# A change to a kernel

A Trainium2 kernel in Tile for eight cores. Each change is traced through the code before it is run; then its result is given, and at the end why.

## The inputs

From the reference program:

~~~python
D_MODEL = 1024
BATCH = 1
SEQ = 1024
DEPTH = 1
A_W = D_MODEL // 2
CONV_A = 31
B_W = D_MODEL // 2
CONV_B = 3
C_HEADS = 8
C_HEAD_DIM = 64
C_W = C_HEADS * C_HEAD_DIM
Q_BLOCK = 128
M_HEADS = 4
M_HEAD_DIM = 64
M_W = M_HEADS * M_HEAD_DIM
MEM_LEN = 256
N_BRANCH = 4
ALPHA = (2.0 * DEPTH) ** 0.25
BETA = (8.0 * DEPTH) ** -0.25
LN_EPS = 1e-5
SPLITS = (
    2 * A_W, A_W,
    B_W, B_W, B_W, B_W,
    C_W, C_W, C_W, C_HEADS, C_W,
    M_W, M_W,
    N_BRANCH * D_MODEL,
)
IN_COLS = sum(SPLITS)
SPLIT_CUTS = tuple(int(c) for c in np.cumsum(SPLITS)[:-1])
kernel_name = 'hybrid_gated_conformer_shortconv_fox_memxattn'
_drawn_inputs = setup_float32
def setup_float32(seed: int = 0) -> dict:
    key = jax.random.key(0)
    ks = jax.random.split(key, 20)
    f32 = jnp.float32
    nrm = lambda k, shape, scale: jax.random.normal(k, shape, f32) * scale
    return {
        'x': nrm(ks[0], (BATCH, SEQ, D_MODEL), 1.0),
        'mem': nrm(ks[1], (BATCH, MEM_LEN, D_MODEL), 1.0),
        'w_in': nrm(ks[2], (DEPTH, D_MODEL, IN_COLS), D_MODEL ** -0.5),
        'b_forget': jax.random.uniform(ks[3], (DEPTH, C_HEADS), f32, 1.0, 5.0),
        'conv_a_w': nrm(ks[4], (DEPTH, CONV_A, A_W), CONV_A ** -0.5),
        'conv_a_b': nrm(ks[5], (DEPTH, A_W), 0.02),
        'ln_a_g': 1.0 + nrm(ks[6], (DEPTH, A_W), 0.05),
        'ln_a_b': nrm(ks[7], (DEPTH, A_W), 0.02),
        'conv_b_w': nrm(ks[8], (DEPTH, CONV_B, B_W), CONV_B ** -0.5),
        'w_kv_mem': nrm(ks[9], (DEPTH, D_MODEL, 2 * M_W), D_MODEL ** -0.5),
        'mem_ln_g': 1.0 + nrm(ks[10], (D_MODEL,), 0.05),
        'mem_ln_b': nrm(ks[11], (D_MODEL,), 0.02),
        'p_a': nrm(ks[12], (DEPTH, A_W, D_MODEL), BETA * A_W ** -0.5),
        'p_b': nrm(ks[13], (DEPTH, B_W, D_MODEL), BETA * B_W ** -0.5),
        'p_c': nrm(ks[14], (DEPTH, C_W, D_MODEL), BETA * C_W ** -0.5),
        'p_m': nrm(ks[15], (DEPTH, M_W, D_MODEL), BETA * M_W ** -0.5),
        'w_out': nrm(ks[16], (DEPTH, D_MODEL, D_MODEL), BETA * D_MODEL ** -0.5),
        'ln_g': 1.0 + nrm(ks[17], (DEPTH, D_MODEL), 0.05),
        'ln_b': nrm(ks[18], (DEPTH, D_MODEL), 0.02),
    }
def setup_float32(seed=0):
    import zlib
    import numpy as np
    out = dict(_drawn_inputs(seed))
    spreads = {}
    factors = {'mem': 5.878,
     'b_forget': 188.16,
     'conv_a_b': 64.0,
     'ln_a_g': 200.0,
     'ln_a_b': 200.0,
     'w_kv_mem': 5.636,
     'mem_ln_g': 8.0,
     'mem_ln_b': 22.44,
     'p_m': 5.514,
     'ln_b': 2.909,
     'conv_a_w': 2.865,
     'conv_b_w': 8.0,
     'p_b': 8.0,
     'p_c': 64.0}
    for name, (base, spread) in spreads.items():
        noise = np.random.default_rng([zlib.crc32(name.encode()), seed]).standard_normal(out[name].shape)
        drawn = base * np.exp(spread * noise) if base else spread * noise
        out[name] = __import__('jax').numpy.asarray(drawn.astype(out[name].dtype))
    for name, factor in factors.items():
        out[name] = (out[name] * factor).astype(out[name].dtype)
    return out
def setup_inputs():
    return {k: jnp.asarray(v).astype(jnp.bfloat16) for k, v in setup_float32(0).items()}
~~~

## The kernel

This version passes the check below. Parts that the changes do not touch are left out, as marked.

~~~python
import concourse.bass as bass
from concourse import mybir
BF = mybir.dt.bfloat16
F32 = mybir.dt.float32
ALU = mybir.AluOpType
ACT = mybir.ActivationFunctionType
AX = mybir.AxisListType
ds = bass.ds
GROUPS = [list(range(8))]
ALPHA = 2.0 ** 0.25
EPS = 1e-5
O_AU, O_AV, O_AG = 0, 512, 1024
O_BH, O_BB, O_BC, O_BG = 1536, 2048, 2560, 3072
O_Q, O_K, O_V, O_F, O_CG = 3584, 4096, 4608, 5120, 5128
O_MQ, O_MG, O_G = 5640, 5896, 6152
def input_shard_spec():
    return {}
def kernel(tc, ins, outs):
    nc = tc.nc
    x = ins["x"][0]
    mem = ins["mem"][0]
    w_in = ins["w_in"][0].rearrange("(k p) c -> p k c", p=128)
    out = outs[0][0]
    cp = tc.sbuf_pool(name="const", bufs=1)
    rp = tc.sbuf_pool(name="roll", bufs=2)
    p1 = tc.psum_pool(name="p1", bufs=4)
    p2 = tc.psum_pool(name="p2", bufs=2)
    bp = tc.sbuf_pool(name="big", bufs=9)
    ORD = {mybir.EngineType.PE, mybir.EngineType.SP, mybir.EngineType.DVE, mybir.EngineType.Activation}
    with cp as cp, rp as rp, p1 as p1, p2 as p2, bp as bp, tc.manual_schedule(engines=ORD):
        T = lambda shape, dt, name: cp.tile(shape, dt, name=name)
        def big(shape):
            return bp.tile(shape, BF, name="wbig")
        def ps1(dt=F32):
# ... lines 35 to 97 stand in the diff
                                base=0, pattern=[[-1, 128]], channel_multiplier=1)
        maskn = T([128, 128], BF, "maskn")
        nc.gpsimd.memset(maskn[:], 0.0)
        nc.gpsimd.affine_select(out=maskn[:], in_=maskn[:], compare_op=ALU.is_ge, fill=-1e30,
                                base=0, pattern=[[-1, 128]], channel_multiplier=1)
        triu = T([128, 128], F32, "triu")
# ... lines 104 to 106 left out
        onesf = T([128, 128], F32, "onesf")
        nc.gpsimd.memset(onesf[:], 1.0)
        nhalf = T([128, 1], F32, "nhalf")
        nc.gpsimd.memset(nhalf[:], -0.5)
        onesb = T([128, 128], BF, "onesb")
        nc.gpsimd.memset(onesb[:], 1.0)
        rev32 = T([32, 32], BF, "rev32")
        nc.gpsimd.memset(rev32[:], 0.0)
        nc.gpsimd.affine_select(out=rev32[:], in_=rev32[:], compare_op=ALU.not_equal, fill=1.0,
                                base=-31, pattern=[[1, 32]], channel_multiplier=1)
        rev4 = T([4, 4], BF, "rev4")
# ... lines 118 to 129 stand in the diff
        nc.gpsimd.memset(rawb[:], 0.0)
        nc.gpsimd.dma_start(out=rawa[1:32, 0:64], in_=ins["conv_a_w"][0][:, ds(gc64, 64)])
        nc.gpsimd.dma_start(out=rawa[0:31, 64:128], in_=ins["conv_a_w"][0][:, ds(gc64, 64)])
        nc.gpsimd.dma_start(out=rawb[1:4, 0:64], in_=ins["conv_b_w"][0][:, ds(gc64, 64)])
        nc.gpsimd.dma_start(out=rawb[0:3, 64:128], in_=ins["conv_b_w"][0][:, ds(gc64, 64)])
        cab16 = T([128, 1], BF, "cab16")
        for h in range(2):
            nc.gpsimd.dma_start(
                out=cab16[64 * h:64 * h + 64, :],
                in_=ins["conv_a_b"][0, ds(gc64, 64)].rearrange("(c o) -> c o", o=1),
            )
        lag16 = T([128, 4], BF, "lag16")
# ... lines 142 to 159 stand in the diff
        def transpose8(dst, src):
            pt = ps1(BF)
            for k in range(8):
                nc.tensor.transpose(pt[:, k * 128:(k + 1) * 128], src[:, k * 128:(k + 1) * 128], ident[:])
            evac(dst, pt[:].rearrange("p (k r) -> p k r", k=8))
        def proj(w, h):
            ps = ps1()
            for k in range(8):
                nc.tensor.matmul(ps[:], lhsT=w[:, k, :], rhs=xT[:, k, h * 512:(h + 1) * 512],
                                 start=(k == 0), stop=(k == 7))
            return ps
        xT = T([128, 8, 1024], BF, "xT")
        qa = T([67, 1024], BF, "qa")
# ... lines 173 to 179 stand in the diff
            nc.scalar.mul(out=qa[0:64, sl], in_=ps[0:64, :], mul=0.125)
            nc.vector.tensor_copy(out=ka[0:64, sl], in_=ps[64:128, :])
        def f_vf(g):
            ps = ps1()
            for i4 in range(4):
                i = g * 4 + i4
                for k in range(8):
# ... lines 187 to 213 stand in the diff
            val = T([128, nl], BF, name + "v")
            nc.vector.tensor_scalar(out=val[:], in0=ps[:, 0:nl], scalar1=scale, scalar2=None, op0=ALU.mult)
            wt = T([128, nl, 64], BF, name)
            nc.gpsimd.tensor_tensor(
                out=wt[:],
                in0=val[:].unsqueeze(2).to_broadcast([128, nl, 64]),
                in1=e64[:].unsqueeze(1).to_broadcast([128, nl, 64]),
                op=ALU.mult,
            )
# ... lines 223 to 242 stand in the diff
            nc.scalar.activation(out=sg[:], in_=ps[64:128, :], func=ACT.Tanh, scale=0.5)
            for ph in range(2):
                nc.vector.scalar_tensor_tensor(
                    out=ha[64 * ph:64 * ph + 64, 16 + h * 256:16 + h * 256 + 256],
                    in0=sg[:].rearrange("p (t f) -> p t f", f=2)[:, :, ph],
                    scalar=1.0,
                    in1=ps[0:64, :].rearrange("p (t f) -> p t f", f=2)[:, :, ph],
                    op0=ALU.add, op1=ALU.mult)
        send_a = T([64, 8, 2, 128], BF, "send_a")
        send_b = T([64, 8, 2, 128], BF, "send_b")
        gc = T([64, 1024], BF, "gc")
        def f_cg(h):
            ps = proj(w_cg, h)
            th = rp.tile([128, 512], BF, name="th")
            nc.scalar.activation(out=th[:], in_=ps[:], func=ACT.Tanh, scale=0.5)
            nc.vector.scalar_tensor_tensor(out=gc[:, h * 512:(h + 1) * 512], in0=th[0:64, :], scalar=1.0,
                                           in1=ps[0:64, :], op0=ALU.add, op1=ALU.mult)
            nc.vector.scalar_tensor_tensor(
                out=send_a[:, h * 4:h * 4 + 4, 1, :],
                in0=th[64:128, :].rearrange("p (s r) -> p s r", r=128), scalar=1.0,
                in1=ps[64:128, :].rearrange("p (s r) -> p s r", r=128), op0=ALU.add, op1=ALU.mult)
        cva = {}
        def f_conva(part):
# ... lines 266 to 271 left out
            if part == 1:
                for ph in range(2):
                    nc.scalar.activation(
                        out=send_a[:, :, 0, :].rearrange("p s (t f) -> p s t f", f=2)[:, :, :, ph],
                        in_=psa[64 * ph:64 * ph + 64, :].rearrange("p (s t) -> p s t", s=8),
                        func=ACT.Identity, bias=cab[64 * ph:64 * ph + 64, :])
        recv_a = T([128, 4, 256], BF, "recv_a")
        recv_b = T([128, 4, 256], BF, "recv_b")
        def exchange(recv, send, stream):
            with tc.collective(replica_groups=GROUPS, shared_outs=[recv[:]], sems=1, stream=stream) as cc:
                inc = cc.remote_dma_broadcast_einops(
# ... lines 283 to 291 stand in the diff
            bcb = rp.tile([128, 512], BF, name="bcb")
            nc.scalar.copy(out=bcb[:], in_=pA[:])
            bst[h] = bcb
        def f_b2(h):
            bcb = bst[h]
            pB = proj(w_b2, h)
# ... lines 298 to 308 left out
        def f_convb():
            psb = ps1()
            for s in range(2):
                nc.tensor.matmul(psb[:], lhsT=wcb[:, 2 * s:2 * s + 2, :].rearrange("p f c -> p (f c)"),
                                 rhs=hb[:, 16 - s:16 - s + 512], start=(s == 0), stop=(s == 1))
            for ph in range(2):
                nc.vector.tensor_tensor(
# ... lines 316 to 341 stand in the diff
                nc.vector.bn_stats(out=st[:, h, :], in_=src[:, h * 512:(h + 1) * 512])
            nc.vector.bn_aggr(out=mv[:], in_=st[:])
# ... lines 344 to 378 stand in the diff
            for k in range(8):
# ... lines 380 to 391 stand in the diff
            n = (i + 1) * 128
            ps = ps2()
            for c0 in range(0, n, 512):
                c1 = min(n, c0 + 512)
                nc.tensor.matmul(ps[:, c0:c1], lhsT=qa[:, i * 128:(i + 1) * 128], rhs=ka[:, c0:c1],
                                 start=True, stop=(c1 < n))
            nc.tensor.matmul(ps[:, n - 128:n], lhsT=ident[:], rhs=maskn[:], start=False, stop=True)
            nm = rp.tile([128, 1], F32, name="nm", bufs=4)
# ... lines 400 to 406 left out
        def att_t(i):
            n = (i + 1) * 128
            pb = PB[i][0]
            pt = ps1(BF)
# ... lines 411 to 415 left out
        def att_v(i):
            pbt, rs = PT[i], PB[i][1]
            po = ps1()
# ... lines 419 to 422 left out
        def f_zc():
            pt = ps1(BF)
            for i in range(8):
                nc.tensor.transpose(pt[0:64, i * 128:(i + 1) * 128], oN[:, i, :], ident[:])
            nc.vector.tensor_tensor(out=send_b[:, :, 1, :], in0=pt[0:64, :].rearrange("p (s r) -> p s r", r=128),
                                    in1=gc[:].rearrange("p (s r) -> p s r", r=128), op=ALU.mult)
        gt = T([128, 4, 1024], BF, "gt")
        def f_g(i):
            n, h, w = w_g[i]
            ps = ps1()
# ... lines 433 to 590 stand in the diff
~~~

## The check

Each version is built for the chip and then run in the instruction-level simulator with its race detector on. The run must end, and the outputs must be finite and agree with the reference within bounds. A version can fail by a data race, a semaphore race, a deadlock, NaN or inf, wrong values, a read of memory that it has not written, or a refusal by the build. The simulator fills memory that was never written with NaN and refuses most reads of bytes that still belong to an earlier tile. Tile gives a tile its slot at its first write; tiles of one tag take their slots in the order in which the code first writes them, while other ready work may be reordered; a deadlock over slots is found when the kernel is built. The race detector takes semaphore waits and drains, with what follows from them, as order. Queue order serves between TensorE's matmuls and transposes, except in the row-tile case below; on another engine it does not order a compute instruction's write after an earlier compute instruction's read, whatever the distance. It also counts as data races, when nothing orders them, two engines on one PSUM bank and 32-partition quadrant, reads included; two matmuls from different row tiles of one tiling mode into one bank and quadrant; and two Pool instructions in which different Q7 cores both read or both write the same 16 partitions, the cores being counted from each operand's start partition. A wait on an engine's compute instruction covers its earlier compute instructions. Most reads of SBUF or PSUM bytes last written under another tensor's name are refused, padding included.

## Change 1, to the kernel above

~~~diff
--- before.py
+++ after.py
@@ -35,63 +35,6 @@
             return p1.tile([128, 512 if dt == F32 else 1024], dt, name="bank")
         def ps2():
             return p2.tile([128, 1024], F32, name="bank2")
-        xr = []
-        def load_x(lo, hi, srcap):
-            for i in range(lo, hi):
-                t = rp.tile([128, 1024], BF, name="xr", bufs=8)
-                nc.sync.dma_start(out=t[:], in_=srcap[i * 128:(i + 1) * 128, :])
-                xr.append(t)
-        def wpair(name, o1, o2):
-            t = T([128, 8, 128], BF, name)
-            nc.sync.dma_start(out=t[:, :, 0:64], in_=w_in[:, :, ds(c64 + o1, 64)])
-            nc.sync.dma_start(out=t[:, :, 64:128], in_=w_in[:, :, ds(c64 + o2, 64)])
-            return t
-        load_x(0, 4, x)
-        pid = nc.sync.partition_id()
-        c64 = pid * 64
-        w_qk = wpair("w_qk", O_Q, O_K)
-        w_vf = T([128, 8, 65], BF, "w_vf")
-        nc.sync.dma_start(out=w_vf[:, :, 0:64], in_=w_in[:, :, ds(c64 + O_V, 64)])
-        nc.sync.dma_start(out=w_vf[:, :, 64:65], in_=w_in[:, :, ds(pid + O_F, 1)])
-        load_x(4, 8, x)
-        w_a = wpair("w_a", O_AU, O_AV)
-        w_cg = wpair("w_cg", O_CG, O_AG)
-        w_b1 = wpair("w_b1", O_BC, O_BB)
-        w_b2 = wpair("w_b2", O_BH, O_BG)
-        xo = T([128, 1024], BF, "xo")
-        nc.sync.dma_start(out=xo[:], in_=x[ds(pid * 128, 128), :])
-        load_x(0, 2, mem)
-        memr = xr[8:]
-        w_kv = big([128, 8, 512])
-        nc.sync.dma_start(out=w_kv[:], in_=ins["w_kv_mem"][0].rearrange("(k p) c -> p k c", p=128))
-        mgb = T([128, 1024], BF, "mgb")
-        mbb = T([128, 1024], BF, "mbb")
-        nc.sync.dma_start(out=mgb[:], in_=ins["mem_ln_g"][:].unsqueeze(0).to_broadcast([128, 1024]))
-        nc.sync.dma_start(out=mbb[:], in_=ins["mem_ln_b"][:].unsqueeze(0).to_broadcast([128, 1024]))
-        w_m = big([128, 8, 512])
-        nc.sync.dma_start(out=w_m[:], in_=w_in[:, :, O_MQ:O_MQ + 512])
-        w_g = []
-        for n in (3, 1, 0, 2):
-            for h in range(2):
-                t = big([128, 8, 512])
-                o = O_G + n * 1024 + h * 512
-                nc.sync.dma_start(out=t[:], in_=w_in[:, :, o:o + 512])
-                w_g.append((n, h, t))
-        pw = {}
-        for nm, kt in (("p_m", 2), ("p_b", 4), ("p_a", 4), ("p_c", 4)):
-            pw[nm] = big([128, kt, 1024])
-            pat = "(k p) d -> p k d" if nm == "p_m" else "(p k) d -> p k d"
-            nc.sync.dma_start(out=pw[nm][:], in_=ins[nm][0].rearrange(pat, k=kt))
-        w_o = [big([128, 4, 1024]) for _ in range(2)]
-        for h in range(2):
-            nc.sync.dma_start(
-                out=w_o[h][:],
-                in_=ins["w_out"][0].rearrange("(k p) d -> p k d", p=128)[:, 4 * h:4 * h + 4, :],
-            )
-        lng = T([128, 1024], BF, "w_qk")
-        lnb = T([128, 1024], BF, "w_a")
-        nc.sync.dma_start(out=lng[:], in_=ins["ln_g"][0:1, :].to_broadcast([128, 1024]))
-        nc.sync.dma_start(out=lnb[:], in_=ins["ln_b"][0:1, :].to_broadcast([128, 1024]))
         ident = T([128, 128], BF, "ident")
         nc.gpsimd.memset(ident[:], 0.0)
         nc.gpsimd.affine_select(out=ident[:], in_=ident[:], compare_op=ALU.not_equal, fill=1.0,
@@ -118,12 +61,31 @@
         nc.gpsimd.memset(rev4[:], 0.0)
         nc.gpsimd.affine_select(out=rev4[:], in_=rev4[:], compare_op=ALU.not_equal, fill=1.0,
                                 base=-3, pattern=[[1, 4]], channel_multiplier=1)
+        xr = []
+        def load_x(i, srcap, eng):
+            t = rp.tile([128, 1024], BF, name="xr", bufs=8)
+            eng.dma_start(out=t[:], in_=srcap[i * 128:(i + 1) * 128, :])
+            xr.append(t)
+        def wpair(name, o1, o2):
+            t = T([128, 8, 128], BF, name)
+            nc.sync.dma_start(out=t[:, :, 0:64], in_=w_in[:, :, ds(c64 + o1, 64)])
+            nc.sync.dma_start(out=t[:, :, 64:128], in_=w_in[:, :, ds(c64 + o2, 64)])
+            return t
+        for i in range(4):
+            load_x(i, x, nc.scalar if i % 2 else nc.sync)
+        pid = nc.sync.partition_id()
+        c64 = pid * 64
+        apid = nc.scalar.partition_id()
         gpid = nc.gpsimd.partition_id()
         gc64 = gpid * 64
+        w_qk = wpair("w_qk", O_Q, O_K)
+        for i in range(4, 8):
+            load_x(i, x, nc.sync)
+        w_vf = T([128, 8, 65], BF, "w_vf")
+        nc.sync.dma_start(out=w_vf[:, :, 0:64], in_=w_in[:, :, ds(c64 + O_V, 64)])
+        nc.sync.dma_start(out=w_vf[:, :, 64:65], in_=w_in[:, :, ds(pid + O_F, 1)])
         bfg = T([128, 1], BF, "bfg")
-        nc.gpsimd.dma_start(
-            out=bfg[:], in_=ins["b_forget"][:, ds(gpid, 1)].to_broadcast([128, 1])
-        )
+        nc.scalar.dma_start(out=bfg[:], in_=ins["b_forget"][:, ds(apid, 1)].to_broadcast([128, 1]))
         rawa = T([32, 128], BF, "rawa")
         rawb = T([4, 128], BF, "rawb")
         nc.gpsimd.memset(rawa[:], 0.0)
@@ -142,18 +104,58 @@
         lab16 = T([128, 4], BF, "lab16")
         nc.gpsimd.dma_start(out=lag16[:], in_=ins["ln_a_g"][0].rearrange("(p k) -> p k", k=4))
         nc.gpsimd.dma_start(out=lab16[:], in_=ins["ln_a_b"][0].rearrange("(p k) -> p k", k=4))
+        w_a = wpair("w_a", O_AU, O_AV)
+        w_cg = wpair("w_cg", O_CG, O_AG)
+        load_x(0, mem, nc.sync)
+        load_x(1, mem, nc.sync)
+        memr = xr[8:]
+        xo = T([128, 1024], BF, "xo")
+        nc.sync.dma_start(out=xo[:], in_=x[ds(pid * 128, 128), :])
+        w_b1 = wpair("w_b1", O_BC, O_BB)
+        w_b2 = wpair("w_b2", O_BH, O_BG)
+        mgb = T([128, 1024], BF, "mgb")
+        mbb = T([128, 1024], BF, "mbb")
+        nc.sync.dma_start(out=mgb[:], in_=ins["mem_ln_g"][:].unsqueeze(0).to_broadcast([128, 1024]))
+        nc.sync.dma_start(out=mbb[:], in_=ins["mem_ln_b"][:].unsqueeze(0).to_broadcast([128, 1024]))
+        w_kv = T([128, 8, 64], BF, "w_kv")
+        nc.sync.dma_start(
+            out=w_kv[:], in_=ins["w_kv_mem"][0].rearrange("(k p) c -> p k c", p=128)[:, :, ds(c64, 64)])
+        w_m = big([128, 8, 512])
+        nc.sync.dma_start(out=w_m[:], in_=w_in[:, :, O_MQ:O_MQ + 512])
+        w_g = []
+        for n in (3, 1, 0, 2):
+            for h in range(2):
+                t = big([128, 8, 512])
+                o = O_G + n * 1024 + h * 512
+                nc.sync.dma_start(out=t[:], in_=w_in[:, :, o:o + 512])
+                w_g.append((n, h, t))
+        pw = {}
+        for nm, kt in (("p_m", 2), ("p_b", 4), ("p_a", 4), ("p_c", 4)):
+            pw[nm] = big([128, kt, 1024])
+            pat = "(k p) d -> p k d" if nm == "p_m" else "(p k) d -> p k d"
+            nc.sync.dma_start(out=pw[nm][:], in_=ins[nm][0].rearrange(pat, k=kt))
+        w_o = [big([128, 4, 1024]) for _ in range(2)]
+        for h in range(2):
+            nc.sync.dma_start(
+                out=w_o[h][:],
+                in_=ins["w_out"][0].rearrange("(k p) d -> p k d", p=128)[:, 4 * h:4 * h + 4, :],
+            )
+        lng = T([128, 1024], BF, "w_qk")
+        lnb = T([128, 1024], BF, "w_a")
+        nc.sync.dma_start(out=lng[:], in_=ins["ln_g"][0:1, :].to_broadcast([128, 1024]))
+        nc.sync.dma_start(out=lnb[:], in_=ins["ln_b"][0:1, :].to_broadcast([128, 1024]))
         wz = T([128, 512], BF, "pm")
         nc.vector.memset(wz[:], 0.0)
-        lnw = T([128, 1], F32, "lnw")
-        nc.vector.memset(lnw[:], 1.0)
-        nc.scalar.activation(out=lnw[:], in_=lnw[:], func=ACT.Ln)
+        spw = T([128, 1], F32, "spw")
+        nc.vector.memset(spw[:], 0.0)
+        nc.scalar.activation(out=spw[:], in_=spw[:], func=ACT.Softplus)
         pw0 = ps2()
         for _ in range(8):
             nc.tensor.matmul(pw0[:, 0:512], lhsT=wz[:, 0:128], rhs=wz[:], start=True, stop=True)
         flip = [0]
         def evac(out_, in_):
             flip[0] += 1
-            if flip[0] % 5 in (1, 3, 0):
+            if flip[0] % 3 != 2:
                 nc.vector.tensor_copy(out=out_, in_=in_)
             else:
                 nc.scalar.copy(out=out_, in_=in_)
@@ -173,7 +175,8 @@
         ka = T([67, 1024], BF, "ka")
         nc.gpsimd.memset(qa[64:67, :], 1.0)
         v = T([128, 8, 64], BF, "v")
-        ft = T([128, 8], F32, "ft")
+        sp = T([128, 8], F32, "sp")
+        nbf = T([128, 1], F32, "nbf")
         def f_qk(h):
             ps = proj(w_qk, h)
             sl = slice(h * 512, (h + 1) * 512)
@@ -187,27 +190,20 @@
                     nc.tensor.matmul(ps[:, i4 * 65:i4 * 65 + 65], lhsT=xT[:, k, i * 128:(i + 1) * 128],
                                      rhs=w_vf[:, k, :], start=(k == 0), stop=(k == 7))
             pv = ps[:, 0:260].rearrange("p (i c) -> p i c", c=65)
-            nc.vector.tensor_scalar(out=ft[:, g * 4:g * 4 + 4], in0=pv[:, :, 64], scalar1=bff[:],
-                                    scalar2=None, op0=ALU.add)
+            nc.scalar.activation(out=sp[:, g * 4:g * 4 + 4], in_=pv[:, :, 64], func=ACT.Softplus,
+                                 scale=-1.0, bias=nbf[:])
             nc.vector.tensor_copy(out=v[:, g * 4:g * 4 + 4, :], in_=pv[:, :, 0:64])
         for i in range(4):
             transpose8(xT[:, :, i * 128:(i + 1) * 128], xr[i])
         f_qk(0)
+        nc.vector.tensor_scalar(out=nbf[:], in0=bfg[:], scalar1=-1.0, scalar2=None, op0=ALU.mult)
+        for i in range(4, 8):
+            transpose8(xT[:, :, i * 128:(i + 1) * 128], xr[i])
+        f_vf(0)
+        f_vf(1)
+        f_qk(1)
         e64 = T([128, 64], BF, "e64")
         nc.vector.tensor_tensor(out=e64[:], in0=ident[:, 0:64], in1=ident[:, 64:128], op=ALU.add)
-        cab = T([128, 1], F32, "cab")
-        nc.vector.tensor_copy(out=cab[:], in_=cab16[:])
-        bff = T([128, 1], F32, "bff")
-        nc.vector.tensor_copy(out=bff[:], in_=bfg[:])
-        lag = T([128, 4], F32, "lag")
-        nc.vector.tensor_scalar(out=lag[:], in0=lag16[:], scalar1=0.5, scalar2=None, op0=ALU.mult)
-        lab = T([128, 4], F32, "lab")
-        nc.vector.tensor_scalar(out=lab[:], in0=lab16[:], scalar1=0.5, scalar2=None, op0=ALU.mult)
-        f_vf(0)
-        for i in range(4, 8):
-            transpose8(xT[:, :, i * 128:(i + 1) * 128], xr[i])
-        f_vf(1)
-        f_qk(1)
         def conv_weights(raw, rev, nl, scale, name):
             ps = ps1()
             nc.tensor.matmul(ps[:, 0:nl], lhsT=raw[:], rhs=rev[:], start=True, stop=True)
@@ -223,20 +219,12 @@
             return wt
         wca = conv_weights(rawa, rev32, 32, 0.5, "wca")
         wcb = conv_weights(rawb, rev4, 4, 1.0, "wcb")
-        na = T([128, 8], F32, "na")
-        nc.vector.scalar_tensor_tensor(out=na[:], in0=ft[:], scalar=-1.0, in1=ft[:], op0=ALU.mult, op1=ALU.min)
-        ef = T([128, 8], F32, "ef")
-        nc.scalar.activation(out=ef[:], in_=na[:], func=ACT.Exp)
-        l1 = T([128, 8], F32, "l1")
-        nc.scalar.activation(out=l1[:], in_=ef[:], func=ACT.Ln, bias=1.0)
-        lf = T([128, 8], F32, "lf")
-        nc.vector.scalar_tensor_tensor(out=lf[:], in0=ft[:], scalar=0.0, in1=l1[:], op0=ALU.min, op1=ALU.subtract)
-        ex = T([128, 9], F32, "ex")
-        nc.vector.memset(ex[:, 0:1], 0.0)
-        nc.vector.tensor_tensor_scan(out=ex[:, 1:9], data0=onesf[:, 0:8], data1=lf[:], initial=0.0,
-                                     op0=ALU.mult, op1=ALU.add)
         ha = T([128, 16 + 512], BF, "ha")
+        hb = T([128, 16 + 512], BF, "hb")
         nc.gpsimd.memset(ha[:, 0:16], 0.0)
+        nc.gpsimd.memset(hb[:, 0:16], 0.0)
+        wca = conv_weights(rawa, rev32, 32, 0.5, "wca")
+        wcb = conv_weights(rawb, rev4, 4, 1.0, "wcb")
         def f_a(h):
             ps = proj(w_a, h)
             sg = rp.tile([64, 512], BF, name="sg")
@@ -283,9 +271,7 @@
                     recv[:], send[:].rearrange("p s t r -> p (s t r)"), remote_sem=cc.sems[0],
                     rearrange="R (c k) (S f) -> S (R c) k f", sizes={"k": 4})
                 cc.wait_inc(cc.sems[0], inc, acquire=[recv[:]])
-        hb = T([128, 16 + 512], BF, "hb")
         gb = T([128, 512], BF, "gb")
-        nc.gpsimd.memset(hb[:, 0:16], 0.0)
         bst = {}
         def f_b1(h):
             pA = proj(w_b1, h)
@@ -316,26 +302,6 @@
                     out=send_b[:, :, 0, :].rearrange("p s (t f) -> p s t f", f=2)[:, :, :, ph],
                     in0=psb[64 * ph:64 * ph + 64, :].rearrange("p (s t) -> p s t", s=8),
                     in1=gb[64 * ph:64 * ph + 64, :].rearrange("p (s t) -> p s t", s=8), op=ALU.mult)
-        xTo = T([128, 8, 128], BF, "xTo")
-        f_a(0)
-        pc = ps1()
-        nc.tensor.matmul(pc[:, 0:8], lhsT=triu[:], rhs=lf[:], start=True, stop=False)
-        nc.tensor.matmul(pc[:, 0:8], lhsT=onesf[:], rhs=ex[:, 0:8], start=False, stop=True)
-        hml = T([128, 8, 3], BF, "hml")
-        r1 = T([128, 8], F32, "r1")
-        r2 = T([128, 8], F32, "r2")
-        nc.vector.tensor_scalar(out=r1[:], in0=pc[:, 0:8], scalar1=-1.0, scalar2=None, op0=ALU.mult)
-        nc.vector.tensor_copy(out=hml[:, :, 0], in_=r1[:])
-        nc.vector.tensor_tensor(out=r2[:], in0=r1[:], in1=hml[:, :, 0], op=ALU.subtract)
-        nc.vector.tensor_copy(out=hml[:, :, 1], in_=r2[:])
-        nc.vector.tensor_tensor(out=r1[:], in0=r2[:], in1=hml[:, :, 1], op=ALU.subtract)
-        nc.vector.tensor_copy(out=hml[:, :, 2], in_=r1[:])
-        f_a(1)
-        pr = ps2()
-        for j in range(8):
-            nc.tensor.matmul(pr[0:3, j * 128:(j + 1) * 128], lhsT=hml[:, j, :], rhs=ident[:], start=True, stop=True)
-        nc.vector.tensor_copy(out=ka[64:67, :], in_=pr[0:3, :])
-        transpose8(xTo[:], xo)
         def layer_norm_stats(src, mv):
             st = rp.tile([128, 2, 6], F32, name="bnst")
             for h in range(2):
@@ -344,35 +310,45 @@
             nc.vector.tensor_scalar(out=mv[:, 1:2], in0=mv[:, 1:2], scalar1=EPS, scalar2=None, op0=ALU.add)
             nc.gpsimd.tensor_tensor(out=mv[:, 1:2], in0=mv[:, 1:2], in1=nhalf[:], op=ALU.pow)
         mnT = T([128, 8, 256], BF, "mnT")
-        mns = []
-        def mem_ln(t):
-            mv = rp.tile([128, 2], F32, name="mv")
+        mns, mvs = [], []
+        def mem_stats(t):
+            mv = rp.tile([128, 2], F32, name="mvm")
             layer_norm_stats(memr[t], mv)
+            mvs.append(mv)
+        def mem_apply(t):
             mf = rp.tile([128, 1024], F32, name="mf", bufs=1)
             mn = rp.tile([128, 1024], BF, name="mn", bufs=2)
-            nc.vector.tensor_scalar(out=mf[:], in0=memr[t][:], scalar1=mv[:, 0:1], scalar2=mv[:, 1:2],
+            nc.gpsimd.tensor_scalar(out=mf[:], in0=memr[t][:], scalar1=mvs[t][:, 0:1], scalar2=mvs[t][:, 1:2],
                                     op0=ALU.subtract, op1=ALU.mult)
             nc.gpsimd.tensor_tensor(out=mf[:], in0=mf[:], in1=mgb[:], op=ALU.mult)
             nc.gpsimd.tensor_tensor(out=mn[:], in0=mf[:], in1=mbb[:], op=ALU.add)
             mns.append(mn)
-        mkT = T([128, 2, 256], F32, "mkT")
-        mvv = T([128, 2, 256], BF, "mvv")
-        def f_mnt():
+        def f_mnt(t):
+            transpose8(mnT[:, :, t * 128:(t + 1) * 128], mns[t])
+        send_k = T([64, 256], F32, "w_vf")
+        send_v = T([128, 128], BF, "send_v")
+        recv_v = T([128, 8, 128], BF, "recv_v")
+        kvs = []
+        def f_kv():
+            ps = ps1()
+            for k in range(8):
+                nc.tensor.matmul(ps[0:64, 0:256], lhsT=w_kv[:, k, :], rhs=mnT[:, k, :],
+                                 start=(k == 0), stop=(k == 7))
+            nc.scalar.copy(out=send_k[:], in_=ps[0:64, 0:256])
+            ps = ps1()
             for t in range(2):
-                transpose8(mnT[:, :, t * 128:(t + 1) * 128], mns[t])
-        def f_mk(j):
-            ps = ps1()
-            for k in range(8):
-                nc.tensor.matmul(ps[:, 0:256], lhsT=w_kv[:, k, j * 128:(j + 1) * 128], rhs=mnT[:, k, :],
-                                 start=(k == 0), stop=(k == 7))
-            nc.scalar.copy(out=mkT[:, j, :], in_=ps[:, 0:256])
-        def f_mv(t):
-            ps = ps1()
-            for k in range(8):
-                nc.tensor.matmul(ps[:, 0:256], lhsT=mnT[:, k, t * 128:(t + 1) * 128], rhs=w_kv[:, k, 256:512],
-                                 start=(k == 0), stop=(k == 7))
-            nc.scalar.copy(out=mvv[:, t, :], in_=ps[:, 0:256])
-        mq = T([128, 2, 128], F32, "mq")
+                for k in range(8):
+                    nc.tensor.matmul(ps[:, t * 64:t * 64 + 64], lhsT=mnT[:, k, t * 128:(t + 1) * 128],
+                                     rhs=w_kv[:, k, :], start=(k == 0), stop=(k == 7))
+            nc.scalar.copy(out=send_v[:], in_=ps[:, 0:128])
+            recv_k = cp.tile([64, 8, 256], F32, name="xT")
+            kvs.append(recv_k)
+            with tc.collective(replica_groups=GROUPS, shared_outs=[recv_k[:], recv_v[:]], sems=2, stream="kv") as cc:
+                i1 = cc.remote_dma_broadcast_einops(recv_k[:], send_k[:], remote_sem=cc.sems[0], repeat="R p f -> S p R f")
+                i2 = cc.remote_dma_broadcast_einops(recv_v[:], send_v[:], remote_sem=cc.sems[1], repeat="R p f -> S p R f")
+                cc.wait_inc(cc.sems[0], i1, acquire=[recv_k[:]])
+                cc.wait_inc(cc.sems[1], i2, acquire=[recv_v[:]])
+        mq = T([64, 4, 128], F32, "mq")
         mgt = T([128, 2, 128], BF, "mgt")
         def f_mq(j):
             ps = ps1()
@@ -380,12 +356,49 @@
                 nc.tensor.matmul(ps[:, 0:128], lhsT=w_m[:, k, j * 128:(j + 1) * 128], rhs=xTo[:, k, :],
                                  start=(k == 0), stop=(k == 7))
             if j < 2:
-                nc.scalar.mul(out=mq[:, j, :], in_=ps[:, 0:128], mul=0.125)
+                for hh in range(2):
+                    nc.scalar.mul(out=mq[:, 2 * j + hh, :], in_=ps[64 * hh:64 * hh + 64, 0:128], mul=0.125)
             else:
                 th = rp.tile([128, 128], BF, name="thm")
                 nc.scalar.activation(out=th[:], in_=ps[:, 0:128], func=ACT.Tanh, scale=0.5)
                 nc.vector.scalar_tensor_tensor(out=mgt[:, j - 2, :], in0=th[:], scalar=1.0, in1=ps[:, 0:128],
                                                op0=ALU.add, op1=ALU.mult)
+        pm = T([128, 4, 256], BF, "pm")
+        sm4 = T([128, 4], F32, "sm4")
+        rm4 = T([128, 4], F32, "rm4")
+        mx = T([128, 4], F32, "mx")
+        pmT = T([128, 8, 128], BF, "pmT")
+        z_m = T([128, 2, 128], BF, "z_m")
+        def m_s():
+            psm = ps2()
+            for h in range(4):
+                nc.tensor.matmul(psm[:, h * 256:(h + 1) * 256], lhsT=mq[:, h, :], rhs=kvs[0][:, h, :],
+                                 start=True, stop=True)
+            nc.vector.tensor_reduce(out=mx[:], in_=psm[:].rearrange("p (h m) -> p h m", h=4), axis=AX.X,
+                                    op=ALU.max, negate=True)
+            for h in range(4):
+                nc.scalar.activation(out=pm[:, h, :], in_=psm[:, h * 256:(h + 1) * 256], func=ACT.Exp,
+                                     bias=mx[:, h:h + 1], accum_out=sm4[:, h:h + 1])
+            nc.vector.reciprocal(out=rm4[:], in_=sm4[:])
+            for h in range(4):
+                nc.gpsimd.tensor_scalar(out=pm[:, h, :], in0=pm[:, h, :], scalar1=rm4[:, h:h + 1], scalar2=None,
+                                        op0=ALU.mult)
+        def m_t():
+            pt = ps1(BF)
+            for h in range(4):
+                for t in range(2):
+                    o = (h * 2 + t) * 128
+                    nc.tensor.transpose(pt[:, o:o + 128], pm[:, h, t * 128:(t + 1) * 128], ident[:])
+            nc.vector.tensor_copy(out=pmT[:].rearrange("p a b -> p (a b)"), in_=pt[:])
+        def m_o():
+            for j in range(2):
+                po = ps1()
+                for hh in range(2):
+                    h = 2 * j + hh
+                    for t in range(2):
+                        nc.tensor.matmul(po[64 * hh:64 * hh + 64, 0:128], lhsT=recv_v[:, 4 + h, t * 64:t * 64 + 64],
+                                         rhs=pmT[:, h * 2 + t, :], start=(t == 0), stop=(t == 1))
+                nc.vector.tensor_tensor(out=z_m[:, j, :], in0=po[:, 0:128], in1=mgt[:, j, :], op=ALU.mult)
         oN = T([128, 8, 64], BF, "oN")
         S, PB, PT = {}, {}, {}
         def att_s(i):
@@ -433,158 +446,182 @@
             for k in range(8):
                 nc.tensor.matmul(ps[:], lhsT=xTo[:, k, :], rhs=w[:, k, :], start=(k == 0), stop=(k == 7))
             nc.scalar.activation(out=gt[:, n, h * 512:(h + 1) * 512], in_=ps[:], func=ACT.Tanh, scale=0.5)
-        fill = [lambda: f_conva(0), lambda: f_conva(1), lambda: f_cg(0), lambda: f_cg(1), "a",
-                lambda: f_b1(0), lambda: f_b2(0), f_mnt, lambda: (f_mk(0), f_mk(1)), lambda: (f_mv(0), f_mv(1)),
-                lambda: (f_mq(0), f_mq(1)), lambda: (f_mq(2), f_mq(3)),
-                lambda: f_b1(1), lambda: f_b2(1), f_convb
-                ] + [(lambda i=i: f_g(i)) for i in range(8)]
-        def filler():
-            if fill:
-                f = fill.pop(0)
-                if f == "a":
-                    exchange(recv_a, send_a, "a")
-                    f = fill.pop(0)
-                f()
+        yv = recv_a[:, :, 0:128]
+        agv = recv_a[:, :, 128:256]
+        bc4 = lambda a: a.unsqueeze(1).to_broadcast([128, 4, 128])
+        mu = T([128, 128], F32, "mu")
+        yc = T([128, 4, 128], F32, "qa")
+        sq = T([128, 4, 128], BF, "sq")
+        u = T([128, 4, 128], F32, "ka")
+        ut = T([128, 4, 128], BF, "hb")
+        uh = T([128, 4, 128], BF, "ha")
+        za = T([128, 4, 128], BF, "za")
+        rsc = T([128, 1], F32, "rsc")
+        dg = T([128, 128], F32, "dg")
+        def a_sum():
+            ps = ps1()
+            for k in range(4):
+                nc.tensor.matmul(ps[:, 0:128], lhsT=onesb[:], rhs=yv[:, k, :], start=(k == 0), stop=(k == 3))
+            nc.vector.tensor_scalar(out=mu[:], in0=ps[:, 0:128], scalar1=1.0 / 512, scalar2=None, op0=ALU.mult)
+            nc.vector.tensor_tensor(out=yc[:], in0=yv, in1=bc4(mu[:]), op=ALU.subtract)
+            nc.scalar.activation(out=sq[:], in_=yc[:], func=ACT.Square)
+        def a_var():
+            ps = ps1()
+            for k in range(4):
+                nc.tensor.matmul(ps[:, 0:1], lhsT=sq[:, k, :], rhs=onesb[:, 0:1], start=(k == 0), stop=(k == 3))
+            nc.vector.tensor_scalar(out=rsc[:], in0=ps[:, 0:1], scalar1=1.0 / 512, scalar2=EPS,
+                                    op0=ALU.mult, op1=ALU.add)
+            nc.gpsimd.tensor_tensor(out=rsc[:], in0=rsc[:], in1=nhalf[:], op=ALU.pow)
+            nc.gpsimd.tensor_scalar(out=dg[:], in0=ident[:], scalar1=rsc[:], scalar2=None, op0=ALU.mult)
+        def a_out():
+            ps = ps1()
+            nc.tensor.matmul(ps[:, 0:128], lhsT=onesf[:], rhs=dg[:], start=True, stop=True)
+            nc.vector.tensor_tensor(out=u[:], in0=yc[:], in1=bc4(ps[:, 0:128]), op=ALU.mult)
+            for k in range(4):
+                nc.scalar.activation(out=ut[:, k, :], in_=u[:, k, :], func=ACT.Tanh, bias=lab[:, k:k + 1],
+                                     scale=lag[:, k:k + 1])
+                nc.gpsimd.tensor_scalar(out=uh[:, k, :], in0=u[:, k, :], scalar1=lag[:, k:k + 1],
+                                        scalar2=lab[:, k:k + 1], op0=ALU.mult, op1=ALU.add)
+            nc.vector.scalar_tensor_tensor(out=za[:], in0=ut[:], scalar=1.0, in1=uh[:], op0=ALU.add, op1=ALU.mult)
+            nc.vector.tensor_tensor(out=za[:], in0=za[:], in1=agv, op=ALU.mult)
+        acc = rp.tile([128, 1024], F32, name="mf", bufs=1)
+        mg = T([128, 1024], BF, "w_b1")
+        def branch(n, z, kt, p, h, first=False, last=False):
+            sl = slice(h * 512, (h + 1) * 512)
+            ps = ps1()
+            for k in range(kt):
+                nc.tensor.matmul(ps[:], lhsT=z[:, k, :], rhs=p[:, k, sl], start=(k == 0), stop=(k == kt - 1))
+            if first:
+                nc.vector.scalar_tensor_tensor(out=acc[:, sl], in0=gt[:, n, sl], scalar=1.0, in1=ps[:],
+                                               op0=ALU.add, op1=ALU.mult)
+            else:
+                tmp = rp.tile([128, 512], F32, name="xr", bufs=8)
+                nc.vector.scalar_tensor_tensor(out=tmp[:], in0=gt[:, n, sl], scalar=1.0, in1=ps[:],
+                                               op0=ALU.add, op1=ALU.mult)
+                eng = nc.vector if last else nc.gpsimd
+                eng.tensor_tensor(out=(mg if last else acc)[:, sl], in0=acc[:, sl], in1=tmp[:], op=ALU.add)
+        xTo = T([128, 8, 128], BF, "xTo")
+        f_a(0)
+        ex = T([128, 9], F32, "ex")
+        nc.vector.memset(ex[:, 0:1], 0.0)
+        nc.vector.tensor_tensor_scan(out=ex[:, 1:9], data0=onesf[:, 0:8], data1=sp[:], initial=0.0,
+                                     op0=ALU.mult, op1=ALU.add)
+        pc = ps1()
+        nc.tensor.matmul(pc[:, 0:8], lhsT=triu[:], rhs=sp[:], start=True, stop=False)
+        nc.tensor.matmul(pc[:, 0:8], lhsT=onesf[:], rhs=ex[:, 0:8], start=False, stop=True)
+        hml = T([128, 8, 3], BF, "hml")
+        r2 = T([128, 8], F32, "r2")
+        r3 = T([128, 8], F32, "r3")
+        nc.vector.tensor_copy(out=hml[:, :, 0], in_=pc[:, 0:8])
+        nc.vector.tensor_tensor(out=r2[:], in0=pc[:, 0:8], in1=hml[:, :, 0], op=ALU.subtract)
+        nc.vector.tensor_copy(out=hml[:, :, 1], in_=r2[:])
+        nc.vector.tensor_tensor(out=r3[:], in0=r2[:], in1=hml[:, :, 1], op=ALU.subtract)
+        nc.vector.tensor_copy(out=hml[:, :, 2], in_=r3[:])
+        f_a(1)
+        pr = ps2()
+        for j in range(8):
+            nc.tensor.matmul(pr[0:3, j * 128:(j + 1) * 128], lhsT=hml[:, j, :], rhs=ident[:], start=True, stop=True)
+        nc.scalar.copy(out=ka[64:67, 0:512], in_=pr[0:3, 0:512])
+        nc.vector.tensor_copy(out=ka[64:67, 512:1024], in_=pr[0:3, 512:1024])
+        cab = T([128, 1], F32, "cab")
+        nc.vector.tensor_copy(out=cab[:], in_=cab16[:])
+        lag = T([128, 4], F32, "lag")
+        nc.vector.tensor_scalar(out=lag[:], in0=lag16[:], scalar1=0.5, scalar2=None, op0=ALU.mult)
+        lab = T([128, 4], F32, "lab")
+        nc.vector.tensor_scalar(out=lab[:], in0=lab16[:], scalar1=0.5, scalar2=None, op0=ALU.mult)
+        f_conva(0)
         att_s(0)
         att_s(1)
-        filler()
+        mem_stats(0)
+        mem_stats(1)
+        mem_apply(0)
+        mem_apply(1)
+        transpose8(xTo[:], xo)
+        f_conva(1)
+        L = lambda f, *a: (lambda: f(*a))
+        fill = [L(f_cg, 0), L(f_cg, 1), L(exchange, recv_a, send_a, "a"), L(f_b1, 0), L(f_b2, 0),
+                L(f_b1, 1), L(f_mnt, 0), L(f_mnt, 1), L(f_mq, 0), L(f_mq, 1), L(f_b2, 1), L(f_mq, 2), L(f_mq, 3),
+                L(f_g, 0), L(f_convb), L(f_kv), L(f_g, 1), L(f_g, 2)]
         for i in range(8):
-            if i in (0, 1):
-                mem_ln(i)
             att_t(i)
             if i < 6:
                 att_s(i + 2)
-            filler()
+            if fill:
+                fill.pop(0)()
             att_v(i)
-            filler()
+            for _ in range(2 if i < 7 else 1):
+                if fill:
+                    fill.pop(0)()
+        while fill:
+            fill.pop(0)()
         f_zc()
         exchange(recv_b, send_b, "b")
-        psm = ps2()
-        for h in range(4):
-            b = 64 * (h % 2)
-            sl_ = (h % 2) * 2 + h // 2
-            nc.tensor.matmul(psm[:, sl_ * 256:(sl_ + 1) * 256], lhsT=mq[b:b + 64, h // 2, :],
-                             rhs=mkT[b:b + 64, h // 2, :], start=True, stop=True)
-        mx = T([128, 4], F32, "mx")
-        nc.vector.tensor_reduce(out=mx[:], in_=psm[:].rearrange("p (h m) -> p h m", h=4), axis=AX.X, op=ALU.max,
-                                negate=True)
-        pm = T([128, 4, 256], BF, "pm")
-        sm4 = T([128, 4], F32, "sm4")
-        for h in range(4):
-            nc.scalar.activation(out=pm[:, h, :], in_=psm[:, h * 256:(h + 1) * 256], func=ACT.Exp,
-                                 bias=mx[:, h:h + 1], accum_out=sm4[:, h:h + 1])
-        rm4 = T([128, 4], F32, "rm4")
-        nc.vector.reciprocal(out=rm4[:], in_=sm4[:])
-        for h in range(4):
-            nc.vector.tensor_scalar(out=pm[:, h, :], in0=pm[:, h, :], scalar1=rm4[:, h:h + 1], scalar2=None,
-                                    op0=ALU.mult)
-        filler()
-        filler()
-        pt = ps1(BF)
-        for h in range(4):
-            for t in range(2):
-                o = (h * 2 + t) * 128
-                nc.tensor.transpose(pt[:, o:o + 128], pm[:, h, t * 128:(t + 1) * 128], ident[:])
-        pmT = T([128, 8, 128], BF, "pmT")
-        nc.vector.tensor_copy(out=pmT[:].rearrange("p a b -> p (a b)"), in_=pt[:])
-        filler()
-        z_m = T([128, 2, 128], BF, "z_m")
-        for j in range(2):
-            po = ps1()
-            for hh in range(2):
-                h = 2 * j + hh
-                for t in range(2):
-                    nc.tensor.matmul(po[64 * hh:64 * hh + 64, 0:128], lhsT=mvv[:, t, h * 64:(h + 1) * 64],
-                                     rhs=pmT[:, (hh * 2 + j) * 2 + t, :], start=(t == 0), stop=(t == 1))
-            nc.vector.tensor_tensor(out=z_m[:, j, :], in0=po[:, 0:128], in1=mgt[:, j, :], op=ALU.mult)
-        filler()
-        yv = recv_a[:, :, 0:128]
-        agv = recv_a[:, :, 128:256]
-        bc4 = lambda a: a.unsqueeze(1).to_broadcast([128, 4, 128])
-        ps = ps1()
-        for k in range(4):
-            nc.tensor.matmul(ps[:, 0:128], lhsT=onesb[:], rhs=yv[:, k, :], start=(k == 0), stop=(k == 3))
-        mu = T([128, 128], F32, "mu")
-        nc.vector.tensor_scalar(out=mu[:], in0=ps[:, 0:128], scalar1=1.0 / 512, scalar2=None, op0=ALU.mult)
-        yc = T([128, 4, 128], F32, "qa")
-        nc.vector.tensor_tensor(out=yc[:], in0=yv, in1=bc4(mu[:]), op=ALU.subtract)
-        sq = T([128, 4, 128], BF, "sq")
-        nc.scalar.activation(out=sq[:], in_=yc[:], func=ACT.Square)
-        filler()
-        ps = ps1()
-        for k in range(4):
-            nc.tensor.matmul(ps[:, 0:1], lhsT=sq[:, k, :], rhs=onesb[:, 0:1], start=(k == 0), stop=(k == 3))
-        rsc = T([128, 1], F32, "rsc")
-        nc.vector.tensor_scalar(out=rsc[:], in0=ps[:, 0:1], scalar1=1.0 / 512, scalar2=EPS, op0=ALU.mult, op1=ALU.add)
-        nc.gpsimd.tensor_tensor(out=rsc[:], in0=rsc[:], in1=nhalf[:], op=ALU.pow)
-        dg = T([128, 128], F32, "dg")
-        nc.vector.tensor_scalar(out=dg[:], in0=ident[:], scalar1=rsc[:], scalar2=None, op0=ALU.mult)
-        filler()
-        filler()
-        ps = ps1()
-        nc.tensor.matmul(ps[:, 0:128], lhsT=onesf[:], rhs=dg[:], start=True, stop=True)
-        rstd = ps[:, 0:128]
-        u = T([128, 4, 128], F32, "ka")
-        nc.vector.tensor_tensor(out=u[:], in0=yc[:], in1=bc4(rstd), op=ALU.mult)
-        ut = T([128, 4, 128], BF, "ut")
-        uh = T([128, 4, 128], BF, "uh")
-        for k in range(4):
-            nc.scalar.activation(out=ut[:, k, :], in_=u[:, k, :], func=ACT.Tanh, bias=lab[:, k:k + 1],
-                                 scale=lag[:, k:k + 1])
-            nc.vector.tensor_scalar(out=uh[:, k, :], in0=u[:, k, :], scalar1=lag[:, k:k + 1],
-                                    scalar2=lab[:, k:k + 1], op0=ALU.mult, op1=ALU.add)
-        za = T([128, 4, 128], BF, "za")
-        nc.vector.scalar_tensor_tensor(out=za[:], in0=ut[:], scalar=1.0, in1=uh[:], op0=ALU.add, op1=ALU.mult)
-        nc.vector.tensor_tensor(out=za[:], in0=za[:], in1=agv, op=ALU.mult)
-        while fill:
-            filler()
-        acc = rp.tile([128, 1024], F32, name="mf", bufs=1)
-        mg = T([128, 1024], BF, "w_b1")
-        def branch(n, z, kt, p, first=False, last=False):
+        a_sum()
+        f_g(3)
+        m_s()
+        f_g(4)
+        a_var()
+        f_g(5)
+        m_t()
+        a_out()
+        f_g(6)
+        m_o()
+        f_g(7)
+        xs = T([128, 1024], F32, "wca")
+        nc.gpsimd.tensor_scalar(out=xs[:], in0=xo[:], scalar1=ALPHA, scalar2=None, op0=ALU.mult)
+        zbv = recv_b[:, :, 0:128]
+        zcv = recv_b[:, :, 128:256]
+        for h in range(2):
+            branch(3, z_m[:], 2, pw["p_m"], h, first=True)
+        for h in range(2):
+            branch(1, zbv, 4, pw["p_b"], h)
+        for h in range(2):
+            branch(0, za[:], 4, pw["p_a"], h)
+        for h in range(2):
+            branch(2, zcv, 4, pw["p_c"], h, last=True)
+        mT = T([128, 8, 128], BF, "w_cg")
+        pouts = [ps1(), ps1()]
+        for q in range(2):
+            pt = ps2()
+            ptb = pt[:, 0:256].bitcast(BF) if hasattr(pt[:, 0:256], "bitcast") else None
+            for k in range(4):
+                kk = 4 * q + k
+                nc.tensor.transpose(ptb[:, k * 128:(k + 1) * 128], mg[:, kk * 128:(kk + 1) * 128], ident[:])
+            evac(mT[:, 4 * q:4 * q + 4, :].rearrange("p a b -> p (a b)"), ptb)
+            for h in range(2):
+                for k in range(4 * q, 4 * q + 4):
+                    nc.tensor.matmul(pouts[h][:], lhsT=mT[:, k, :], rhs=w_o[k // 4][:, k % 4, h * 512:(h + 1) * 512],
+                                     start=(k == 0), stop=(k == 7))
+        st = rp.tile([128, 2, 6], F32, name="bnst")
+        for h in range(2):
+            sl = slice(h * 512, (h + 1) * 512)
+            nc.vector.scalar_tensor_tensor(out=xs[:, sl], in0=pouts[h][:], scalar=0.25, in1=xs[:, sl],
+                                           op0=ALU.mult, op1=ALU.add)
+            nc.vector.bn_stats(out=st[:, h, :], in_=xs[:, sl])
+        mv = rp.tile([128, 2], F32, name="mv")
+        nc.vector.bn_aggr(out=mv[:], in_=st[:])
+        rst = T([128, 1], F32, "rst")
+        nc.vector.tensor_scalar(out=rst[:], in0=mv[:, 1:2], scalar1=EPS, scalar2=None, op0=ALU.add)
+        nc.gpsimd.tensor_tensor(out=rst[:], in0=rst[:], in1=nhalf[:], op=ALU.pow)
+        fin = T([128, 1024], BF, "w_b2")
+        for h in range(2):
+            sl = slice(h * 512, (h + 1) * 512)
+            nc.vector.scalar_tensor_tensor(out=xs[:, sl], in0=xs[:, sl], scalar=mv[:, 0:1], in1=lng[:, sl],
+                                           op0=ALU.subtract, op1=ALU.mult)
+        allr = cp.tile([128, 8, 1024], BF, name="xT")
+        for h in range(2):
+            sl = slice(h * 512, (h + 1) * 512)
+            nc.vector.scalar_tensor_tensor(out=fin[:, sl], in0=xs[:, sl], scalar=rst[:], in1=lnb[:, sl],
+                                           op0=ALU.mult, op1=ALU.add)
+        with tc.collective(replica_groups=GROUPS, shared_outs=[allr[:]], sems=2, stream="f") as cc:
+            incs = []
             for h in range(2):
                 sl = slice(h * 512, (h + 1) * 512)
-                ps = ps1()
-                for k in range(kt):
-                    nc.tensor.matmul(ps[:], lhsT=z[:, k, :], rhs=p[:, k, sl], start=(k == 0), stop=(k == kt - 1))
-                if first:
-                    nc.vector.scalar_tensor_tensor(out=acc[:, sl], in0=gt[:, n, sl], scalar=1.0, in1=ps[:],
-                                                   op0=ALU.add, op1=ALU.mult)
-                else:
-                    tmp = rp.tile([128, 512], F32, name="xr", bufs=8)
-                    nc.vector.scalar_tensor_tensor(out=tmp[:], in0=gt[:, n, sl], scalar=1.0, in1=ps[:],
-                                                   op0=ALU.add, op1=ALU.mult)
-                    eng = nc.vector if last else nc.gpsimd
-                    eng.tensor_tensor(out=(mg if last else acc)[:, sl], in0=acc[:, sl], in1=tmp[:], op=ALU.add)
-        xs = T([128, 1024], F32, "wca")
-        nc.vector.tensor_scalar(out=xs[:], in0=xo[:], scalar1=ALPHA, scalar2=None, op0=ALU.mult)
-        zbv = recv_b[:, :, 0:128]
-        zcv = recv_b[:, :, 128:256]
-        branch(3, z_m[:], 2, pw["p_m"], first=True)
-        branch(1, zbv, 4, pw["p_b"])
-        branch(0, za[:], 4, pw["p_a"])
-        branch(2, zcv, 4, pw["p_c"], last=True)
-        mT = T([128, 8, 128], BF, "w_cg")
-        pt = ps1(BF)
-        for k in range(8):
-            nc.tensor.transpose(pt[:, k * 128:(k + 1) * 128], mg[:, k * 128:(k + 1) * 128], ident[:])
-        nc.vector.tensor_copy(out=mT[:].rearrange("p a b -> p (a b)"), in_=pt[:])
-        rr = xs
+                incs.append(cc.remote_dma_broadcast_einops(
+                    allr[:, :, sl], fin[:, sl], remote_sem=cc.sems[h], repeat="R p f -> S p R f"))
+            for h in range(2):
+                sl = slice(h * 512, (h + 1) * 512)
+                cc.wait_inc(cc.sems[h], incs[h], acquire=[allr[:, :, sl]])
         for h in range(2):
             sl = slice(h * 512, (h + 1) * 512)
-            ps = ps1()
-            for k in range(8):
-                nc.tensor.matmul(ps[:], lhsT=mT[:, k, :], rhs=w_o[k // 4][:, k % 4, sl], start=(k == 0), stop=(k == 7))
-            nc.vector.scalar_tensor_tensor(out=rr[:, sl], in0=ps[:], scalar=0.25, in1=xs[:, sl],
-                                           op0=ALU.mult, op1=ALU.add)
-        mv = rp.tile([128, 2], F32, name="mv")
-        layer_norm_stats(rr, mv)
-        nc.vector.tensor_scalar(out=rr[:], in0=rr[:], scalar1=mv[:, 0:1], scalar2=mv[:, 1:2],
-                                op0=ALU.subtract, op1=ALU.mult)
-        nc.vector.tensor_tensor(out=rr[:], in0=rr[:], in1=lng[:], op=ALU.mult)
-        fin = T([128, 1024], BF, "w_b2")
-        nc.vector.tensor_tensor(out=fin[:], in0=rr[:], in1=lnb[:], op=ALU.add)
-        allr = cp.tile([128, 8, 1024], BF, name="xT")
-        with tc.collective(replica_groups=GROUPS, shared_outs=[allr[:]], sems=1) as cc:
-            inc = cc.remote_dma_broadcast_einops(allr[:], fin[:], remote_sem=cc.sems[0], repeat="R p f -> S p R f")
-            cc.wait_inc(cc.sems[0], inc, acquire=[allr[:]])
-        nc.sync.dma_start(out=out.rearrange("(r p) d -> p r d", p=128), in_=allr[:])
+            nc.sync.dma_start(out=out[:, sl].rearrange("(r p) d -> p r d", p=128), in_=allr[:, :, sl])
~~~

### Trace

1. Hunks in order.
   - Loads (first hunk, 118, 142): moved after the constants, and odd x tiles plus `bfg` go to the ACT queue. `w_kv` leaves the `wbig` tag and becomes `[128, 8, 64]`. Warm-up is `Softplus`; `evac` alternates by 3.
   - 173/187: forget gate by `Softplus` into `sp`; `nbf` is new; `f_vf` moves after all eight transposes.
   - 223: the lf chain goes; `hb` memset moves up; a second pair of `conv_weights` calls appears.
   - 316–344: memory LN is split between DVE and Pool; `f_kv` holds a new "kv" collective with `recv_k` on tag `xT` and `send_k` on tag `w_vf`.
   - 344/380: `mq` becomes `[64, 4, 128]`; `m_s`, `m_t`, `m_o` are new.
   - 433: LN-A becomes functions, `ut`/`uh` take tags `hb`/`ha`, the fill order is new, the tail uses `pouts` with `bitcast`, and the final collective has two halves.

2. Repeated calls: the context keeps `wca = conv_weights(rawa, rev32, 32, 0.5, "wca")`, and the added lines repeat it. Does `bufs=1` deadlock? The first `wca` has one accessor, its Pool write, so its release needs nothing later. The second `val` on DVE waits for the first Pool multiply, which needs `val` and `e64`, both written earlier on DVE. There is no cycle. Closures read the second pair, holding the same values.

3. xr slots: 8 x tiles fill 8 slots. `load_x(0, mem, ...)` waits for the release of an early tile, which follows its `transpose8`. PE reaches those transposes needing only x, `ident` and, for the warm-up matmuls, `wz`; the following `f_qk(0)` needs `w_qk`, issued earlier on SP. The six `tmp` tiles have the same 2048 bytes, and the last mem readers are `mem_apply` on Pool.

4. Forget gate: the old code formed lf = min(f,0) − ln(1+exp(−|f|)) and then r1 = −cumsum. The new one forms sp = softplus(−z−b) = −lf, with `nbf` = −b written before `f_vf(0)`. The cumsum sign therefore matches hml without a negation. Biases are about 188 to 940, so the argument is far below zero, sp is 0, and nothing overflows. Every operand is legal: PSUM into ACT, and one PSUM input per DVE subtract. Whether `Softplus` is supported cannot be derived from the listed function names; it stays a small risk.

5. `pr`: columns 0–511 are bank 0, read by ACT, and 512–1023 are bank 1, read by DVE. In `f_vf`, ACT and DVE both read one bank, and in `pc` only DVE reads. Tile serializes a same-bank pair from two engines, so no collision arises. `ka[64:67]` is complete before `att_s(0)`.

6. Space: added are `w_kv` 1024, `send_v` 256, `recv_v` 2048 and `mq` +1024 bytes, 4352 in all. Removed are `mkT` 2048, `mvv` 1024, and `ut` and `uh` 1024 each, 5120. Small scalars roughly balance, so the total does not grow. Reused tags fit: `send_k` 1024 in 1040, `recv_k` 8192 in 16384, `ut` 1024 in 1056, `xs` 4096 in 4096.

7. Is `xT` still read when peers write `recv_k`? Its readers go through `proj` or `f_vf`; the last is `f_b2(1)`, eleventh in `fill`, while `f_kv` is sixteenth. `shared_outs=[recv_k[:], recv_v[:]]` gives the tile to the collective, whose peers wait for ready signals. `allr` comes third on the tag, after `m_s`. `kvs[0]` is read after `cc.wait_inc(..., acquire=[recv_k[:]])`.

8. Memory attention by index: core r holds w_kv columns 64r to 64r+63. Cores 0–3 thus give K heads, read as `kvs[0][:, h, :]`, and cores 4–7 give V heads, read as `recv_v[:, 4 + h, ...]`. `pmT[:, h * 2 + t]` matches `o = (h * 2 + t) * 128`. `mq` index 2j+hh takes partitions 64hh of block j. In `m_o` each head pair lands on partitions 0–63 and 64–127, which `z_m` keeps. The two `send_v` groups run one after the other in disjoint columns. The Trainium skill's PSUM page says a later `first_mm` clears bits, not data, so the finished group stands.

9. Fill: 18 entries against 3·7+2 = 23 pops, so all are gone before `f_zc`. `f_cg` and `f_conva(1)` precede exchange "a"; `f_convb` precedes exchange "b". `mnT` is filled by `f_mnt` 0 and 1 before `f_kv`. `xTo`, `lag`, `lab` and `cab` are written before use.

10. wbig slots: 15 tiles over 9 slots. `w_m` and eight `w_g` fill them. p_m waits for `f_mq(3)`; p_b, p_a, p_c, w_o0 and w_o1 wait for `f_g(0)` to `f_g(4)`. Could SP block a collective? `a_sum` now stands before `f_g(3)` on PE, while SP sits before w_o0 until `f_g(3)`. If the remote DMAs were issued from SP in program order, exchange "a" would stand behind w_o1 and a cycle would form. The old code put `a_sum` after `f_g(6)`, so it does not settle this. The issuing engine is not printed; ordered engines omit Pool, which is consistent with Pool issuing them. This stays a risk.

11. Pool: the moved operations (`mf`, `pm`, `dg`, `uh`, `xs`) all have SBUF operands on 128 partitions starting at 0, so each Q7 core keeps its own 16. Pointer scalars are fp32. None touches PSUM. `acc` shares `mf` with bufs=1, but its first write follows both `mem_apply` tiles.

12. PSUM slots: `pr` and `pw0` are freed before `att_s(0)` and `att_s(1)` take both p2 slots; no fill uses p2, and `m_s` comes after the last `att_s`. `pouts` takes two of four p1 slots at the first matmul, with no other ps1 afterwards. Accumulations run in separate banks, while transposes go to p2 banks.

13. `ptb`: 256 fp32 words viewed as 512 bf16, 1024 bytes of one bank, and the transposes keep the bf16 type. If `bitcast` were missing, `ptb` would be None and the build would stop; the `hasattr` guard shows doubt, and no printed line proves the method's shape rule.

14. Tail: (xs−mean)·g, then ·rst + b, equals the old layer norm. `rst` is finished on Pool before DVE reads it. Each half has its own semaphore, and its output DMA reads the slice acquired by `acquire=[allr[:, :, sl]]`.

15. Weighing: no fault is established. The riskiest new access is `recv_k` over `xT`, closed by the fill order and `shared_outs`. The residual doubts are the collective's queue, `bitcast` and `Softplus`. The forecast is that it passes.

Verdict before the run: it passes the check (chance of passing: 75 in 100).

### Result

The version passed the check.

## Why change 1 passed

A near version deadlocked:

~~~text
concourse.bass_interp.DeadlockException: Deadlock detected!
Tile wbig_239 (needed by I-241, InstDMACopy from kernel.py::140) is waiting for a slot of tag 'wbig' (without tag= or offset=, a tile's tag is its name) of pool 'big' (bufs=9); all of that tag's slots are held by wbig_222, wbig_224, wbig_226, wbig_228, wbig_230, wbig_232, wbig_234, wbig_236, wbig_238.
If the tiles on a line above must be live at the same time, raise bufs= for their tag or give some of them another tag.
Core 0, ins I-244, InstDMACopy from kernel.py::146 deadlocked waiting for instruction I-241, InstDMACopy from kernel.py::140 to start in instruction I-244
[cut]
~~~

From that version to this one:

~~~diff
--- before.py
+++ after.py
@@ -123,5 +123,4 @@
         w_m = big([128, 8, 512])
         nc.sync.dma_start(out=w_m[:], in_=w_in[:, :, O_MQ:O_MQ + 512])
-        recv_k = bp.tile([64, 8, 256], F32, name="wbig")
         w_g = []
         for n in (3, 1, 0, 2):
@@ -330,4 +329,5 @@
         send_v = T([128, 128], BF, "send_v")
         recv_v = T([128, 8, 128], BF, "recv_v")
+        kvs = []
         def f_kv():
             ps = ps1()
@@ -342,4 +342,6 @@
                                      rhs=w_kv[:, k, :], start=(k == 0), stop=(k == 7))
             nc.scalar.copy(out=send_v[:], in_=ps[:, 0:128])
+            recv_k = cp.tile([64, 8, 256], F32, name="xT")
+            kvs.append(recv_k)
             with tc.collective(replica_groups=GROUPS, shared_outs=[recv_k[:], recv_v[:]], sems=2, stream="kv") as cc:
                 i1 = cc.remote_dma_broadcast_einops(recv_k[:], send_k[:], remote_sem=cc.sems[0], repeat="R p f -> S p R f")
@@ -371,5 +373,5 @@
             psm = ps2()
             for h in range(4):
-                nc.tensor.matmul(psm[:, h * 256:(h + 1) * 256], lhsT=mq[:, h, :], rhs=recv_k[:, h, :],
+                nc.tensor.matmul(psm[:, h * 256:(h + 1) * 256], lhsT=mq[:, h, :], rhs=kvs[0][:, h, :],
                                  start=True, stop=True)
             nc.vector.tensor_reduce(out=mx[:], in_=psm[:].rearrange("p (h m) -> p h m", h=4), axis=AX.X,
@@ -539,6 +541,6 @@
         L = lambda f, *a: (lambda: f(*a))
         fill = [L(f_cg, 0), L(f_cg, 1), L(exchange, recv_a, send_a, "a"), L(f_b1, 0), L(f_b2, 0),
-                L(f_b1, 1), L(f_mnt, 0), L(f_mnt, 1), L(f_mq, 0), L(f_mq, 1), L(f_kv), L(f_b2, 1), L(f_mq, 2), L(f_mq, 3),
-                L(f_g, 0), L(f_convb), L(f_g, 1), L(f_g, 2)]
+                L(f_b1, 1), L(f_mnt, 0), L(f_mnt, 1), L(f_mq, 0), L(f_mq, 1), L(f_b2, 1), L(f_mq, 2), L(f_mq, 3),
+                L(f_g, 0), L(f_convb), L(f_kv), L(f_g, 1), L(f_g, 2)]
         for i in range(8):
             att_t(i)
~~~

The easiest place to break was the slot for `recv_k`. The `wbig` tag has 9 slots for 15 loads: `w_m` and eight `w_g` fill it, then `p_m`, `p_b`, `p_a`, `p_c`, `w_o[0]` and `w_o[1]` wait for `f_mq(3)` and `f_g(0)` to `f_g(4)`. In PE order `m_s()` stands before `f_g(4)`.

The near version made `recv_k` a `wbig` tile too, though its first write comes in `f_kv`, after the `w_o` loads in the code. Tiles of one tag get slots in first-write order, as the section on the check states. So `recv_k` queued behind `w_o[1]`, `w_o[1]` waited for `f_g(4)`, and `f_g(4)` stood behind `m_s()`, which reads `recv_k`.

The message fits. Counting the near version's lines, `kernel.py::140` is the `w_o` load, so `wbig_239` is likely `w_o[1]`, and the nine holders are likely `w_g` 4 to 7, four `pw` and `w_o[0]`. `recv_k` holds none of them. `I-244` is likely the `lng` load behind it on SP.

`recv_k = cp.tile([64, 8, 256], F32, name="xT")` breaks the cycle. Its slot waits only for the readers of `xT`, the last of which, `L(f_b2, 1)`, now stands before `L(f_kv)`. `cc.wait_inc` itself holds no engine; the reads in `m_s()` wait for the count because `acquire=[recv_k[:]]` names the tile.

On a chip. No chip run of this version is shown, and a pass in the simulator leaves that open.

The trace in hindsight. The forecast was right. Step 7 decided it, with `f_b2(1)` eleventh and `f_kv` sixteenth in `fill`; step 10's slot list (p_m after `f_mq(3)`, `w_o1` after `f_g(4)`) recounts correctly and is the list on which the near version jammed. The trace did not connect the two: it did not note that `m_s` stands before `f_g(4)`, so that `recv_k`, first written after the `w_o` loads, could not be on the nine-slot `wbig` in this order. One detail of step 1 is false: of the x tiles only 1 and 3 go to the ACT queue, since `load_x(i, x, nc.sync)` keeps tiles 4 to 7 on SP; nothing later rests on it. The pass settles, for the build and simulator, the doubts over `Softplus` (step 4), `bitcast` (step 13) and SP order (step 10). Step 10's idea that Pool issues the remote DMAs was a guess; the pass does not show the engine.

To carry over. When a receive buffer is moved onto a shared rolling tag, place its first write in that tag's order and check that no earlier tile there waits for work queued behind the buffer's reader.
